# A change to a kernel

A Trainium2 kernel in raw Bass for eight cores. Each change is traced through the code before it is run; then its result is given, and at the end why.

## The inputs

From the reference program:

~~~python
D_MODEL = 2048
BATCH = 1
SEQ = 256
DEPTH = 1
CHUNK = 64
SSD_EXPAND = 2
SSD_D_INNER = SSD_EXPAND * D_MODEL
SSD_HEAD_DIM = 64
SSD_HEADS = SSD_D_INNER // SSD_HEAD_DIM
SSD_GROUPS = 8
SSD_HEADS_PER_GROUP = SSD_HEADS // SSD_GROUPS
SSD_STATE = 128
SSD_CONV = 4
SSD_CONV_DIM = SSD_D_INNER + 2 * SSD_GROUPS * SSD_STATE
SSD_NORM_GROUP = SSD_D_INNER // SSD_GROUPS
ATT_HEAD_DIM = 64
ATT_Q_HEADS = D_MODEL // ATT_HEAD_DIM
ATT_KV_HEADS = 8
ATT_GROUP = ATT_Q_HEADS // ATT_KV_HEADS
ATT_Q_WIDTH = ATT_Q_HEADS * ATT_HEAD_DIM
ATT_KV_WIDTH = ATT_KV_HEADS * ATT_HEAD_DIM
ATT_WINDOW = 128
WINDOW_CHUNKS = ATT_WINDOW // CHUNK
ATT_SCALE = ATT_HEAD_DIM ** -0.5
FFN_HIDDEN = -(-8 * D_MODEL // (3 * 256)) * 256
DEEPNORM_ALPHA = (2 * DEPTH) ** 0.25
DEEPNORM_BETA = (8 * DEPTH) ** -0.25
LN_EPS = 1e-5
RMS_EPS = 1e-5
IN_WIDTHS = (SSD_D_INNER, SSD_CONV_DIM, SSD_HEADS, ATT_Q_WIDTH, ATT_KV_WIDTH, ATT_KV_WIDTH, D_MODEL, D_MODEL)
N_IN = int(sum(IN_WIDTHS))
def setup_inputs(seed: int = 0) -> dict:
    key = jax.random.key(seed)
    ks = jax.random.split(key, 24)
    def nrm(k, shape, scale):
        return jax.random.normal(k, shape, F32) * scale
    x = jax.random.normal(ks[0], (BATCH, SEQ, D_MODEL), F32)
    w_in = nrm(ks[1], (DEPTH, D_MODEL, N_IN), D_MODEL ** -0.5)
    conv_w = nrm(ks[2], (DEPTH, SSD_CONV, SSD_CONV_DIM), SSD_CONV ** -0.5)
    conv_b = nrm(ks[3], (DEPTH, SSD_CONV_DIM), 0.02)
    dt0 = jnp.exp(jax.random.uniform(ks[4], (DEPTH, SSD_HEADS), F32, math.log(1e-3), math.log(1e-1)))
    dt_bias = dt0 + jnp.log(-jnp.expm1(-dt0))
    a_log = jnp.log(jax.random.uniform(ks[5], (DEPTH, SSD_HEADS), F32, 1.0, 16.0))
    d_skip = 1.0 + nrm(ks[6], (DEPTH, SSD_HEADS), 0.02)
    ssd_norm_w = 1.0 + nrm(ks[7], (DEPTH, SSD_D_INNER), 0.02)
    sinks = nrm(ks[8], (DEPTH, ATT_Q_HEADS), 1.0)
    w_pa = nrm(ks[9], (DEPTH, SSD_D_INNER, D_MODEL), SSD_D_INNER ** -0.5)
    w_pb = nrm(ks[10], (DEPTH, ATT_Q_WIDTH, D_MODEL), ATT_Q_WIDTH ** -0.5)
    w_o = nrm(ks[11], (DEPTH, D_MODEL, D_MODEL), DEEPNORM_BETA * D_MODEL ** -0.5)
    ln1_g = 1.0 + nrm(ks[12], (DEPTH, D_MODEL), 0.02)
    ln1_b = nrm(ks[13], (DEPTH, D_MODEL), 0.02)
    w_gu = nrm(ks[14], (DEPTH, D_MODEL, 2 * FFN_HIDDEN), D_MODEL ** -0.5)
    w_down = nrm(ks[15], (DEPTH, FFN_HIDDEN, D_MODEL), DEEPNORM_BETA * FFN_HIDDEN ** -0.5)
    ln2_g = 1.0 + nrm(ks[16], (DEPTH, D_MODEL), 0.02)
    ln2_b = nrm(ks[17], (DEPTH, D_MODEL), 0.02)
    return {"x": x, "w_in": w_in, "conv_w": conv_w, "conv_b": conv_b, "dt_bias": dt_bias,
            "a_log": a_log, "d_skip": d_skip, "ssd_norm_w": ssd_norm_w, "sinks": sinks,
            "w_pa": w_pa, "w_pb": w_pb, "w_o": w_o, "ln1_g": ln1_g, "ln1_b": ln1_b,
            "w_gu": w_gu, "w_down": w_down, "ln2_g": ln2_g, "ln2_b": ln2_b}
def setup_inputs(seed=0):
    import zlib
    import numpy as np
    out = dict(_drawn_inputs(seed))
    spreads = {}
    factors = {'conv_b': 7.481,
     'd_skip': 8.0,
     'ssd_norm_w': 8.0,
     'sinks': 56.905,
     'ln1_g': 2.783,
     'ln1_b': 2.667,
     'ln2_g': 8.444,
     'ln2_b': 8.216,
     'w_pb': 2.898}
    for name, (base, spread) in spreads.items():
        noise = np.random.default_rng([zlib.crc32(name.encode()), seed]).standard_normal(out[name].shape)
        drawn = base * np.exp(spread * noise) if base else spread * noise
        out[name] = __import__('jax').numpy.asarray(drawn.astype(out[name].dtype))
    for name, factor in factors.items():
        out[name] = (out[name] * factor).astype(out[name].dtype)
    return out
~~~

## The kernel

This version passes the check below. Parts that the changes do not touch are left out, as marked.

~~~python
from contextlib import ExitStack
import numpy as np
import concourse.bass as bass
from concourse import mybir
F32 = mybir.dt.float32
F32R = mybir.dt.float32r
ACT = mybir.ActivationFunctionType
ALU = mybir.AluOpType
AX = mybir.AxisListType
P = 128
CORES = 8
D_MODEL = 2048
SEQ = 256
OWN = SEQ // CORES
QUADS = P // OWN
QUAD_W = D_MODEL // QUADS
SSD_INNER = 2 * D_MODEL
SSD_HEADS = 64
SSD_GROUPS = 8
GROUP_HEADS = SSD_HEADS // SSD_GROUPS
SSD_STATE = 128
HEAD_DIM = 64
GROUP_W = SSD_INNER // SSD_GROUPS
CONV_TAPS = 4
CONV_DIM = SSD_INNER + 2 * SSD_GROUPS * SSD_STATE
Q_HEADS = 32
KV_HEADS = 8
KV_PAIRS = KV_HEADS // 2
ATT_CHUNK = 64
KEYS = 2 * ATT_CHUNK
KV_WIDTH = KV_HEADS * HEAD_DIM
FFN_HIDDEN = -(-8 * D_MODEL // (3 * 256)) * 256
HIDDEN_Q = FFN_HIDDEN // QUADS
HIDDEN_ROUNDS = [512, 512, HIDDEN_Q - 1024]
ALPHA = 2 ** 0.25
ATT_SCALE = HEAD_DIM ** -0.5
LN_EPS = 1e-5
RMS_EPS = 1e-5
Z_COL = 0
XS_COL = SSD_INNER
B_COL = XS_COL + SSD_INNER
C_COL = B_COL + SSD_GROUPS * SSD_STATE
DT_COL = Z_COL + SSD_INNER + CONV_DIM
Q_COL = DT_COL + SSD_HEADS
K_COL = Q_COL + Q_HEADS * HEAD_DIM
V_COL = K_COL + KV_WIDTH
GA_COL = V_COL + KV_WIDTH
GB_COL = GA_COL + D_MODEL
KT = D_MODEL // P
KT_H = FFN_HIDDEN // P
H_BLOCKS = HIDDEN_Q // P
CHUNK = 2048
RING = 10 * CHUNK
LOAD = 2 * CHUNK
LANDINGS = 12
TAIL = 15
IN_FLIGHT = 2 * LOAD
TURNS = 3
FEATS = 6
HALF = CHUNK // 2
DT_HALF = (KT // 2 + 1) * SSD_HEADS
REACH = CONV_TAPS - 1
FIRST_LIGHTS = 6
LIGHTS_PER_GROUP = 12
W_Q, W_Z0, W_Z1, W_GA, W_GB, W_PB, W_PA, W_O, W_GU, W_DOWN = 0, 1, 2, 3, 4, 5, 6, 7, 8, 14
WIDE_TILES = [KT] * 6 + [2 * KT, KT] + [KT] * 6 + [KT_H + 1]
K_PAST, K_WIN, K_QSUM, K_SEL, K_KEYS = 0, 128, 256, 384, 512
K_TRI, K_CAUSAL, K_DIAG, K_VALID = 640, 672, 736, 768
K_WIDTH = 770
F_CONV = 0
F_BIAS = F_CONV + SSD_GROUPS * FEATS * CONV_TAPS
F_NORM = F_BIAS + SSD_GROUPS * FEATS
F_WIDTH = F_NORM + 2 * KT
PACK = K_WIDTH + F_WIDTH + KT * (REACH + OWN)
R_DT, R_ALOG, R_SKIP = KV_HEADS, KV_HEADS + SSD_HEADS, KV_HEADS + 2 * SSD_HEADS
R_SMALL = KV_HEADS + 3 * SSD_HEADS
def schedule():
    steps, count = [], {"chunk": 0, "turn": 0}
    def add(kind, *details, chunk=False, turns=0):
        c = t = None
        if chunk:
            c = count["chunk"]
            count["chunk"] += 1
        if turns:
            t = count["turn"]
            count["turn"] += turns
        steps.append((kind, c, t, details))
    wide = [(w, k) for w, n in enumerate(WIDE_TILES) for k in range(n)]
    at = [0]
    def lights(n):
        for w, k in wide[at[0]:at[0] + n]:
            add("wide", w, k, chunk=True)
        at[0] += n
# ... lines 94 to 142 left out
            lights(upto - LIGHTS_PER_GROUP * f // FEATS)
    rest = W_PA * KT + KT - at[0]
    for f in range(3):
        for kind, details, turns in extra[SSD_GROUPS, f]:
            add(kind, *details, turns=turns)
        lights(rest // 3 if f < 2 else rest - 2 * (rest // 3))
    lights(KT)
    add("merge", turns=1)
    add("ln_params", turns=4)
    lights(KT)
    add("norm", 0, turns=2)
    add("x1_turn", turns=1)
    for r in range(len(HIDDEN_ROUNDS)):
        lights(2 * KT)
        add("h_turn", r, turns=1)
    lights(KT_H + 1)
    add("norm", 1, turns=2)
    assert at[0] == len(wide)
    return steps
def chunk_cols(kind, details):
    if kind == "dt":
        return 2 * DT_HALF
    if kind == "wide":
        w, k = details
        if W_GU <= w < W_DOWN:
            return QUADS * HIDDEN_ROUNDS[(w - W_GU) // 2]
        if w == W_DOWN and k >= KT_H - 1:
            return HALF
    return CHUNK
def load_plan(chunk_steps):
    cols = [chunk_cols(kind, details) for kind, c, t, details in chunk_steps]
    total = len(cols)
    lone = {total - 3, total - 2, total - 1}
    loads, held, chunk, at, begin = [], [], 0, 0, 0
    while chunk < total:
        ring, most = RING, LOAD
        end = chunk + 1
        while (chunk not in lone and end < total and end not in lone and sum(cols[chunk:end + 1]) <= most):
            end += 1
        width = sum(cols[chunk:end])
        if at + width > ring:
            at = 0
        free = max([last for lo, hi, last in held if lo < at + width and hi > at], default=0)
        loads.append((chunk, end, at, width, free, begin))
        held.append((at, at + width, end))
        begin += P * width
        at += width
        chunk = end
    places = []
    for n, (first, end, at, width, free, begin) in enumerate(loads):
        assert n < LANDINGS or free >= loads[n - LANDINGS][1]
        for c in range(first, end):
            places.append((n, at + sum(cols[first:c]), cols[c]))
    return loads, places
def hybrid_trunk(nc, a, out):
    steps = schedule()
    turn_of = {(kind,) + details: t for kind, c, t, details in steps if t is not None}
    chunk_steps = [s for s in steps if s[1] is not None]
    chunk_of = {(kind,) + details: c for kind, c, t, details in chunk_steps}
    loads, places = load_plan(chunk_steps)
    with ExitStack() as ctx:
        def sem(name):
            return ctx.enter_context(nc.semaphore(name))
        place = [(nc.sbuf_base + 63) // 64 * 64]
        def sbuf(name, *shape, dtype=F32, at=None):
            size = 4 * int(np.prod(shape))
            offset = place[0] if at is None else at[0]
            (place if at is None else at)[0] = offset + (size + 31) // 32 * 32
            assert offset + size <= nc.sbuf_usable_end, name
            return nc.alloc_sbuf_tensor_at(name + "_sb", [P, *shape], dtype, offset=offset)
# ... lines 213 to 222 left out
        cst, feat = pack[:, 0:K_WIDTH], pack[:, K_WIDTH:K_WIDTH + F_WIDTH]
# ... lines 224 to 226 left out
        after = sbuf("after", P)
        alpha_eye = sbuf("alpha_eye", P)
        rows = sbuf("rows", R_SMALL)
# ... lines 230 to 274 left out
        x1 = sbuf("x1", QUAD_W, at=mixer_only)
        x1_t = sbuf("x1_t", QUADS, P, at=mixer_only)
        gate_h = sbuf("gate_h", 512, at=mixer_only)
        hidden = sbuf("hidden", HIDDEN_Q, at=mixer_only)
        hidden_t = sbuf("hidden_t", H_BLOCKS, P, at=mixer_only)
        assert mixer_only[0] <= mixer_end
        quad_halves = sbuf("quad_halves", nc.vector.BN_STATS_DIM)
        quad_stat = sbuf("quad_stat", nc.vector.BN_AGGR_DIM)
        row_stat = sbuf("row_stat", 2)
        quad_dev = sbuf("quad_dev", 1)
        ln_rstd = sbuf("ln_rstd", 1)
        sqrt_warm = sbuf("sqrt_warm", 1)
        wide_ps = ctx.enter_context(nc.psum_tensor("wide_ps", [P, 2, 512], F32))
        tall_ps = ctx.enter_context(nc.psum_tensor("tall_ps", [P, 2, 512], F32))
        turn_ps = ctx.enter_context(nc.psum_tensor("turn_ps", [P, TURNS, 512], F32))
        y_ps = ctx.enter_context(nc.psum_tensor("y_ps", [P, 512], F32))[:]
        sinks = small[:, 0:KV_HEADS]
        dt_bias, a_log, d_skip = (small[:, o:o + SSD_HEADS] for o in (R_DT, R_ALOG, R_SKIP))
        rows_landed, consts_landed, params_landed = sem("rows_landed"), sem("consts_landed"), sem("params_landed")
# ... lines 294 to 298 left out
        chunk_used = sem("chunk_used")
        wide_taken = [sem(f"wide_taken{n}") for n in range(2)]
        kv_taken = sem("kv_taken")
        turn_done = sem("turn_done")
        turn_taken = [sem(f"turn_taken{n}") for n in range(TURNS)]
# ... lines 304 to 307 left out
        alog_exp, sp_arg, sp_exp, steps_ready = sem("alog_exp"), sem("sp_arg"), sem("sp_exp"), sem("steps_ready")
        own_terms_ready, seg_ready, decay_ready = sem("own_terms_ready"), sem("seg_ready"), sem("decay_ready")
        mix_ready, y_done, y_taken = sem("mix_ready"), sem("y_done"), sem("y_taken")
        y_var, y_sqrt, y_normed = sem("y_var"), sem("y_sqrt"), sem("y_normed")
        shifted, exp_done, prob_ready = sem("shifted"), sem("exp_done"), sem("prob_ready")
        merge_ready = sem("merge_ready")
        ln_quad, ln_dev, ln_sqrt = sem("ln_quad"), sem("ln_dev"), sem("ln_sqrt")
        warm_set = sem("warm_set")
        pool_step, consts_made = sem("pool_step"), sem("consts_made")
        ln_out = sem("ln_out")
        out_stored = sem("out_stored")
        dve_step = sem("dve_step")
        def wait_chunk(eng, c):
            eng.wait_ge(chunk_used, c + 1)
        def wait_landed(eng, n):
            eng.wait_ge(load_landed[n % LANDINGS], 16 * (n // LANDINGS + 1))
        def weights_of(c):
            n, at, width = places[c]
            return ring[:, at:at + width]
        def wait_wide(eng, w):
            wait_chunk(eng, chunk_of["wide", w, WIDE_TILES[w] - 1])
        def wait_turn(eng, t):
            eng.wait_ge(turn_done, t + 1)
        def wait_turn_taken(eng, t):
            eng.wait_ge(turn_taken[t % TURNS], t // TURNS + 1)
        def wait_wide_taken(eng, w):
            eng.wait_ge(wide_taken[w % 2], w // 2 + 1)
        def turn(t):
            return turn_ps[:, t % TURNS, :]
        def wide(w):
            return wide_ps[:, w % 2, :]
        split_chunks = [s for s in chunk_steps if s[0] in ("dt", "kv") or s[0] == "tall" and s[3][1] != 1]
        split_index = {(kind,) + details: n for n, (kind, c, t, details) in enumerate(split_chunks)}
        def half_columns(kind, m):
            n = DT_HALF if kind == "dt" else HALF
            return slice(n * m, n * (m + 1))
        def wait_half_free(eng, index, m):
            if index and m == 0:
                eng.wait_ge(half_used, index)
            elif index:
                wait_chunk(eng, split_chunks[index - 1][1])
        def hidden_round(r):
            return sum(HIDDEN_ROUNDS[:r]), HIDDEN_ROUNDS[r]
        block = ctx.enter_context(nc.Block())
        @block.sync
        def _(sp_eng):
            sp_eng.dma_start(rows[0:QUADS], a["rows"]).then_inc(rows_landed, 16)
            sp_eng.dma_start(pack[:], a["pack"]).then_inc(consts_landed, 16)
            params = places[chunk_of["wide", W_PA, 0]][0]
            for n, (first, end, at, width, free, begin) in enumerate(loads):
                if free:
                    sp_eng.wait_ge(chunk_used, free)
                if first >= len(places) - TAIL:
                    wait_landed(sp_eng, max(m for m in range(n - 1) if sum(loads[i][3] for i in range(m, n + 1)) > IN_FLIGHT))
                src = a["weights"][begin:begin + P * width].rearrange("(p c) -> p c", p=P)
                sp_eng.dma_start(ring[:, at:at + width], src).then_inc(load_landed[n % LANDINGS], 16)
                if n == 0:
                    sp_eng.dma_start(x_raw[:].rearrange("p n k t -> p (n k t)"), a["x_win"]).then_inc(x_landed, 16)
                if n == params:
                    sp_eng.dma_start(ln_rows[0:QUADS], a["ln_rows"]).then_inc(params_landed, 16)
            for n in range(2):
                cols = slice(QUAD_W // 2 * n, QUAD_W // 2 * (n + 1))
                sp_eng.wait_ge(ln_out, 2 + n)
                sp_eng.dma_start(out[:, cols], res[:, cols]).then_inc(out_stored, 16)
            sp_eng.wait_ge(out_stored, 32)
        @block.gpsimd
        def _(pool):
            nc.gpsimd.memset(ones[:], 1.0).then_inc(pool_step, 1)
            nc.gpsimd.memset(alpha_eye[:], ALPHA).then_inc(pool_step, 1)
            nc.gpsimd.memset(kz[:], 0.0).then_inc(kz_zeroed, 1)
            nc.gpsimd.memset(sqrt_warm[:], 1.0).then_inc(warm_set, 1)
            pool.wait_ge(pool_step, 2)
            nc.gpsimd.affine_select(ident[:], ones[:], [[-1, P]], ALU.is_equal, 0.0, base=0, channel_multiplier=1
                                    ).then_inc(consts_made, 1)
            nc.gpsimd.affine_select(after[:], ones[:], [[-1, P]], ALU.is_gt, 0.0, base=0, channel_multiplier=1
                                    ).then_inc(consts_made, 1)
            nc.gpsimd.affine_select(alpha_eye[:], alpha_eye[:], [[-1, P]], ALU.is_equal, 0.0, base=0, channel_multiplier=1
                                    ).then_inc(consts_made, 1)
        @block.tensor
        def _(pe):
            def begin_turn(t):
                if t >= TURNS:
                    wait_turn_taken(pe, t - TURNS)
            def chunk_here(c):
                wait_landed(pe, places[c][0])
                return weights_of(c)
            def turn_tiles(t, tiles):
                begin_turn(t)
                for n, tile in enumerate(tiles):
                    mm = pe.transpose(turn(t)[:, P * n:P * n + P], tile, ident[:])
                mm.then_inc(turn_done, 1)
            def stationary(w, k):
                if w < W_PB:
                    return x_own[:, k, REACH:REACH + OWN]
                if w == W_PB:
                    src, n = yatt_t, k
                elif w == W_PA:
                    return y_t[:, k // KT, k % KT, :]
                else:
                    src, n = (merged_t if w == W_O else x1_t if w < W_DOWN else hidden_t), k
                return src[:, n // QUADS, OWN * (n % QUADS):OWN * (n % QUADS) + OWN]
            def wide_chunk(c, w, k):
                last = k == WIDE_TILES[w] - 1
                if k == 0 and w >= 2:
                    wait_wide_taken(pe, w - 2)
                if w == W_PB and k == 0:
                    for u in range(2):
                        wait_turn_taken(pe, turn_of["attend", u])
                if w == W_PA and k % KT == 0:
                    wait_turn_taken(pe, turn_of["y_turn", k // KT])
                if w == W_O and k == 0:
                    wait_turn_taken(pe, turn_of["merge",])
                if w == W_GU and k == 0:
                    wait_turn_taken(pe, turn_of["x1_turn",])
                if w == W_DOWN and k == 0:
                    for r in range(len(HIDDEN_ROUNDS)):
                        wait_turn_taken(pe, turn_of["h_turn", r])
                residual = w in (W_O, W_DOWN)
                if k == 0 and w == W_O:
                    for j in range(QUADS):
                        for b in range(QUADS):
                            pe.matmul(wide(w)[OWN * j:OWN * j + OWN, P * b:P * b + P], x_own[:, QUADS * j + b, REACH:REACH + OWN],
                                      alpha_eye[:], start=b == 0, stop=False, skip_group_check=True)
                elif k == 0 and w == W_DOWN:
                    for j in range(QUADS):
                        pe.matmul(wide(w)[OWN * j:OWN * j + OWN, :], alpha_eye[:, OWN * j:OWN * (j + 1)], x1[:],
                                  start=True, stop=False)
                n = HIDDEN_ROUNDS[(w - W_GU) // 2] if W_GU <= w < W_DOWN else QUAD_W
                first = 0
                if w == W_DOWN and k >= KT_H - 1:
                    n = QUAD_W // 2
                    first, k = n * (k - KT_H + 1), KT_H - 1
                weights = chunk_here(c)
                for j in range(QUADS):
                    mm = pe.matmul(wide(w)[OWN * j:OWN * j + OWN, first:first + n], stationary(w, k), weights[:, n * j:n * j + n],
                                   start=k == 0 and not residual, stop=last, skip_group_check=w == W_O)
                mm.then_inc(chunk_used, 1)
            def split_half(m, *chunk):
                done = 2 * split_index[chunk] + m + 1
                pe.wait_ge(hi_done, done)
                pe.wait_ge(lo_done, done)
                return w_hi[:, m, :], w_lo[:, m, :]
            def split_products(bank, step, *chunk):
                for m in range(2):
# ... lines 452 to 459 left out
                    if m == 0:
                        mm.then_inc(half_used, 1)
                mm.then_inc(chunk_used, 1)
            def tall_chunk(c, g, f):
                n = FEATS * g + f
                if n < 2:
                    pe.wait_ge(kv_taken, n + 1)
                else:
                    pe.wait_ge(proj_taken, n - 1)
                bank = tall_ps[:, n % 2, :]
                if f == 1:
                    weights = chunk_here(c)
                    for k in range(KT):
                        mm = pe.matmul(bank[:, 0:3 * (REACH + OWN)], weights[:, P * k:P * k + P],
                                       x_own[:, k:k + 1, :].to_broadcast([P, 3, REACH + OWN]),
                                       start=k == 0, stop=k == KT - 1)
                    mm.then_inc(chunk_used, 1)
                    return
                split_products(bank, P, "tall", g, f)
            pe.wait_ge(rows_landed, 16)
            pe.wait_ge(consts_landed, 16)
            for kind, c, t, details in steps:
# ... lines 482 to 501 left out
                elif kind == "kv":
                    for m in range(2):
# ... lines 504 to 511 left out
                        if m == 0:
                            mm.then_inc(half_used, 1)
                    mm.then_inc(chunk_used, 1)
                elif kind == "decay_sums":
                    pe.wait_ge(steps_ready, 1)
# ... lines 517 to 519 left out
                    pe.matmul(turn(t)[:, SSD_HEADS:2 * SSD_HEADS], cst[:, K_WIN:K_WIN + P], nda[:, 1, :], start=True, stop=True
                              ).then_inc(turn_done, 1)
                elif kind == "k_turn":
                    pe.wait_ge(kv_taken, 1)
                    turn_tiles(t, [k_tm[:, P * n:P * n + P] for n in range(KV_PAIRS)])
                elif kind == "tall":
                    tall_chunk(c, *details)
                elif kind == "wide":
                    wide_chunk(c, *details)
                elif kind == "decay":
                    pe.wait_ge(own_terms_ready, details[0] + 1)
                    begin_turn(t)
                    pe.matmul(turn(t)[:, 0:GROUP_HEADS * OWN], ones[:], own_terms[:].rearrange("p h l -> p (h l)"),
                              start=True, stop=True).then_inc(turn_done, 1)
                elif kind == "scores_cb":
                    g = details[0]
                    pe.wait_ge(conv_act, FEATS * g + 2)
                    begin_turn(t)
                    for m in range(2):
                        mm = pe.matmul(turn(t)[:, OWN * m:OWN * m + OWN], b_act[:, g % 2, P * m:P * m + P], c_act[:, g % 2, :],
                                       start=True, stop=True)
                    mm.then_inc(turn_done, 1)
                elif kind == "x_turn":
                    g, f = details
# ... lines 544 to 565 left out
                elif kind == "scores":
# ... lines 567 to 570 left out
                    for n in range(4):
                        pair, odd = divmod(4 * u + n, 2)
                        mm = pe.matmul(turn(t)[:, KEYS * n:KEYS * n + KEYS], q_t[:, pair, :], kz[:, odd, pair, :],
                                       start=True, stop=True)
                    mm.then_inc(turn_done, 1)
                elif kind == "p_turn":
                    u = details[0]
                    pe.wait_ge(prob_ready, u + 1)
                    turn_tiles(t, [prob[:, 4 * u + n, :] for n in range(4)])
                elif kind == "attend":
                    u = details[0]
                    wait_turn_taken(pe, turn_of["p_turn", u])
                    begin_turn(t)
                    for n in range(4):
                        pair = (4 * u + n) // 2
                        mm = pe.matmul(turn(t)[:, P * n:P * n + P], v_tm[:, P * pair:P * pair + P], prob_t[:, 4 * u + n, :],
                                       start=True, stop=True)
                    mm.then_inc(turn_done, 1)
                elif kind == "merge":
                    pe.wait_ge(merge_ready, 1)
                    turn_tiles(t, [merged[:, P * n:P * n + P] for n in range(QUADS)])
                elif kind == "norm":
                    n = details[0]
                    for u, (ready, stat) in enumerate(((ln_quad, quad_stat), (ln_dev, quad_dev))):
                        pe.wait_ge(ready, n + 1)
                        begin_turn(t + u)
                        pe.matmul(turn(t + u)[:, 0:2 - u], cst[:, K_QSUM:K_QSUM + P], stat[:], start=True, stop=True
                                  ).then_inc(turn_done, 1)
                elif kind == "x1_turn":
                    pe.wait_ge(ln_out, 1)
                    turn_tiles(t, [x1[:, P * n:P * n + P] for n in range(QUADS)])
                elif kind == "h_turn":
                    lo, size = hidden_round(details[0])
                    wait_wide_taken(pe, W_GU + 2 * details[0] + 1)
                    turn_tiles(t, [hidden[:, lo + P * n:lo + P * n + P] for n in range(size // P)])
        @block.scalar
        def _(act):
            A = nc.scalar.activation
            for kind, c, t, details in steps:
                if kind == "small":
                    wait_turn(act, t)
                    A(small[:], turn(t)[:, 0:R_SMALL], ACT.Copy).then_inc(turn_taken[t % TURNS], 1)
                    wait_turn_taken(act, t)
                    A(exp_alog[:], a_log, ACT.Exp).then_inc(alog_exp, 1)
                elif kind == "x_split":
# ... lines 616 to 618 left out
                elif kind in ("dt_split", "kv_split", "tall_split"):
                    chunk = (kind.removesuffix("_split"),) + details
                    weights, index = weights_of(chunk_of[chunk]), split_index[chunk]
                    wait_landed(act, places[chunk_of[chunk]][0])
                    if index == 0:
                        act.wait_ge(x_lo_done, 2)
# ... lines 625 to 683 left out
                elif kind == "p_turn":
                    u = details[0]
                    wait_turn(act, t)
                    A(prob_t[:, 4 * u:4 * u + 4, :].rearrange("p a t -> p (a t)"), turn(t), ACT.Copy
                      ).then_inc(turn_taken[t % TURNS], 1)
                elif kind == "attend":
                    u = details[0]
# ... lines 691 to 693 left out
                    A(yatt_t[HEAD_DIM:P, 2 * u:2 * u + 2, :], o[HEAD_DIM:P, 1], ACT.Copy
                      ).then_inc(turn_taken[t % TURNS], 1)
                elif kind in ("merge", "x1_turn"):
                    wait_turn(act, t)
                    dst = merged_t if kind == "merge" else x1_t
                    A(dst[:].rearrange("p a t -> p (a t)"), turn(t), ACT.Copy).then_inc(turn_taken[t % TURNS], 1)
                elif kind == "norm":
                    if details[0] == 0:
                        act.wait_ge(warm_set, 1)
                    A(sqrt_warm[:], sqrt_warm[:], ACT.Sqrt)
                    wait_turn_taken(act, t + 1)
                    A(ln_rstd[:], ln_rstd[:], ACT.Sqrt).then_inc(ln_sqrt, 1)
                elif kind == "h_turn":
                    lo, size = hidden_round(details[0])
                    wait_turn(act, t)
                    A(hidden_t[:, lo // P:(lo + size) // P, :].rearrange("p a t -> p (a t)"), turn(t)[:, 0:size], ACT.Copy
                      ).then_inc(turn_taken[t % TURNS], 1)
                elif kind == "wide" and details[1] == WIDE_TILES[details[0]] - 1:
                    w = details[0]
                    if w == W_Q:
                        wait_wide(act, w)
                        A(q_sb[:], wide(w), ACT.Copy, scale=ATT_SCALE).then_inc(wide_taken[w % 2], 1)
                    elif w in (W_Z0, W_Z1):
                        wait_wide(act, w)
                        A(z_act[:, w - W_Z0, :], wide(w), ACT.Silu).then_inc(wide_taken[w % 2], 1)
                    elif w in (W_GA, W_GB):
                        wait_wide(act, w)
                        A((gate_a if w == W_GA else gate_b)[:], wide(w), ACT.Sigmoid).then_inc(wide_taken[w % 2], 1)
                    elif W_GU <= w < W_DOWN and (w - W_GU) % 2 == 0:
                        wait_wide(act, w)
# ... lines 724 to 728 left out
        def _(dve):
            V = nc.vector
            stepped = [0]
            def link(ins):
                ins.then_inc(dve_step, 1)
                stepped[0] += 1
                dve.wait_ge(dve_step, stepped[0])
            def heads(v, g):
                return v[:, :, GROUP_HEADS * g:GROUP_HEADS * g + GROUP_HEADS].unsqueeze(3).to_broadcast([P, 2, GROUP_HEADS, OWN])
# ... lines 738 to 794 left out
            def shift_scores(u, t):
                half = slice(4 * u, 4 * u + 4)
                wait_turn(dve, t)
                keys = cst[:, K_KEYS:K_KEYS + KEYS].unsqueeze(1).to_broadcast([P, 4, KEYS])
                V.tensor_tensor(prob[:, half, :], turn(t).rearrange("p (a s) -> p a s", a=4), keys, ALU.add
                                ).then_inc(turn_taken[t % TURNS], 1)
                wait_turn_taken(dve, t)
                link(V.tensor_reduce(peak[:, half], prob[:, half, :], AX.X, ALU.max))
                link(V.tensor_tensor(peak[:, half], peak[:, half], sinks[:, half], ALU.max))
                link(V.tensor_tensor(sink_d[:, half], sinks[:, half], peak[:, half], ALU.subtract))
                V.tensor_tensor(prob[:, half, :], prob[:, half, :], peak[:, half].unsqueeze(2).to_broadcast([P, 4, KEYS]), ALU.subtract
                                ).then_inc(shifted, 1)
            def normalize(u):
                half = slice(4 * u, 4 * u + 4)
                dve.wait_ge(exp_done, u + 1)
                link(V.tensor_reduce(denom[:, half], prob[:, half, :], AX.X, ALU.add))
                link(V.tensor_tensor(denom[:, half], denom[:, half], sink_d[:, half], ALU.add))
                link(V.reciprocal(denom[:, half], denom[:, half]))
                V.tensor_tensor(prob[:, half, :], prob[:, half, :], denom[:, half].unsqueeze(2).to_broadcast([P, 4, KEYS]), ALU.mult
                                ).then_inc(prob_ready, 1)
            def layer_norm(n, t):
                w = W_O if n == 0 else W_DOWN
                wait_wide(dve, w)
                wait_turn_taken(dve, turn_of["ln_params",] + 3)
                link(V.bn_stats(quad_halves[:], wide(w)))
                V.bn_aggr(quad_stat[:], quad_halves[:]).then_inc(ln_quad, 1)
                wait_turn(dve, t)
                V.tensor_copy(row_stat[:], turn(t)[:, 0:2]).then_inc(turn_taken[t % TURNS], 1)
                wait_turn_taken(dve, t)
                link(V.tensor_tensor(quad_dev[:], quad_stat[:, 0:1], row_stat[:, 0:1], ALU.subtract))
                V.tensor_tensor(quad_dev[:], quad_dev[:], quad_dev[:], ALU.mult).then_inc(ln_dev, 1)
                V.scalar_tensor_tensor(res[:], wide(w), row_stat[:, 0:1], ln_par[:, 2 * n, :], ALU.subtract, ALU.mult
                                       ).then_inc(wide_taken[w % 2], 1)
                wait_wide_taken(dve, w)
                wait_turn(dve, t + 1)
                V.scalar_tensor_tensor(ln_rstd[:], turn(t + 1)[:, 0:1], LN_EPS, row_stat[:, 1:2], ALU.add, ALU.add
                                       ).then_inc(turn_taken[(t + 1) % TURNS], 1)
                dve.wait_ge(ln_sqrt, n + 1)
                link(V.reciprocal(ln_rstd[:], ln_rstd[:]))
                dst, parts = (x1, 1) if n == 0 else (res, 2)
                for h in range(parts):
                    cols = slice(QUAD_W // parts * h, QUAD_W // parts * (h + 1))
                    V.scalar_tensor_tensor(dst[:, cols], res[:, cols], ln_rstd[:], ln_par[:, 2 * n + 1, cols], ALU.mult, ALU.add
                                           ).then_inc(ln_out, 1)
            dve.wait_ge(consts_landed, 16)
            for kind, c, t, details in steps:
                if kind == "dt_sum":
# ... lines 842 to 941 left out
                elif kind == "wide" and details[1] == WIDE_TILES[details[0]] - 1:
# ... lines 943 to 947 left out
                    elif w == W_PA:
                        wait_wide(dve, w)
                        wait_wide_taken(dve, W_GA)
                        wait_wide_taken(dve, W_PB)
                        V.tensor_tensor(merged[:], gate_a[:], wide(w), ALU.mult).then_inc(wide_taken[w % 2], 1)
                        wait_wide_taken(dve, w)
                        V.tensor_tensor(merged[:], merged[:], gate_b[:], ALU.add).then_inc(merge_ready, 1)
# ... lines 955 to 960 left out
def constants(core):
    s, l = np.arange(P)[:, None], np.arange(P)[None, :]
    own = np.arange(OWN)[None, :]
    cst = np.zeros((P, K_WIDTH), np.float32)
    first = (core * OWN // ATT_CHUNK + 1) * ATT_CHUNK - SEQ
    own0 = core * OWN - first - P
    cst[:, K_PAST:K_PAST + P] = np.where(s < own0, 1.0, 0.0) + 0 * l
    cst[:, K_WIN:K_WIN + P] = np.where(l < own0, (s > l) & (s < own0), -1.0 * ((s >= own0) & (s <= l)))
    cst[:, K_QSUM:K_QSUM + P] = np.where(s % OWN == l % OWN, 1.0 / QUADS, 0.0)
    cst[:QUADS, K_SEL:K_SEL + P] = s[:QUADS] == l // OWN
    cst[:, K_KEYS:K_KEYS + KEYS] = np.where(np.arange(KEYS) + first + SEQ - KEYS >= 0, 0.0, -1e30)
    cst[:, K_TRI:K_TRI + OWN] = (s >= own0) & (s - own0 <= own)
    cst[:, K_CAUSAL:K_CAUSAL + OWN] = 1.0
    cst[:, K_CAUSAL + OWN:K_CAUSAL + 2 * OWN] = s - own0 <= own
    cst[:, K_DIAG:K_DIAG + OWN] = s - own0 == own
# ... lines 976 to 978 left out
def kernel(**inputs):
# ... lines 980 to 983 left out
    def row_tiles(w):
        return w.reshape(-1, P, w.shape[1])
    def quad_rows(w, blocks):
        return w.reshape(QUADS, blocks, P, -1).transpose(1, 0, 2, 3).reshape(QUADS * blocks, P, -1)
    def tall(g):
        starts = [B_COL + P * g, C_COL + P * g] + [XS_COL + GROUP_W * g + P * f for f in range(4)]
        return np.stack([row_tiles(w_in[:, o:o + P]).transpose(1, 0, 2).reshape(P, -1) for o in starts])
# ... lines 991 to 996 left out
    def gu_round(lo, size):
        return np.stack([quad_rows(gu[:, up, :, lo:lo + size].reshape(D_MODEL, -1), QUADS) for up in range(2)])
# ... lines 999 to 1005 left out
    w_down = quad_rows(v["w_down"], H_BLOCKS)
    w_dt = row_tiles(w_in[:, DT_COL:Q_COL]).transpose(1, 0, 2).reshape(P, -1)
    parts = {
# ... lines 1009 to 1011 left out
        "w_wide": np.stack([row_tiles(w) for w in wides]),
        "w_pb": w_pb,
        "w_pa": np.concatenate([quad_rows(v["w_pa"][n * D_MODEL:(n + 1) * D_MODEL], 4) for n in range(2)]),
        "w_o": quad_rows(v["w_o"], QUADS),
        "w_gu": np.stack([gu_round(512 * r, 512) for r in range(2)]),
        "w_gu_last": gu_round(1024, HIDDEN_ROUNDS[2]),
        "w_down": w_down[:-1],
        "w_down_last": w_down[-1].reshape(P, QUADS, 2, -1).transpose(2, 0, 1, 3).reshape(2, P, -1),
    }
    def chunk_weights(kind, details):
        if kind == "dt":
            return parts["w_dt"]
        if kind == "kv":
            return parts["w_kv"][details[0]]
        if kind == "tall":
            return parts["w_tall"][details[0], details[1]]
        w, k = details
        if w < W_PB:
            return parts["w_wide"][w, k]
        if w == W_PB:
            return parts["w_pb"][k]
        if w == W_PA:
            return parts["w_pa"][k]
        if w == W_O:
            return parts["w_o"][k]
        if w == W_DOWN:
            return parts["w_down"][k] if k < KT_H - 1 else parts["w_down_last"][k - KT_H + 1]
        r, up = divmod(w - W_GU, 2)
        return parts["w_gu"][r, up, k] if r < 2 else parts["w_gu_last"][up, k]
    chunk_steps = [s for s in schedule() if s[1] is not None]
    weights = []
    for first, end, *rest in load_plan(chunk_steps)[0]:
        block = [chunk_weights(kind, details) for kind, c, t, details in chunk_steps[first:end]]
        weights.append(np.concatenate(block, axis=1).reshape(-1))
# ... lines 1046 to 1053 left out
    def columns(tokens):
        return np.ascontiguousarray(tokens.T.reshape(KT, P, -1).transpose(1, 0, 2))
    maps = []
    for core in range(CORES):
# ... lines 1058 to 1066 left out
    args = {n: nc.dram_tensor(n, w.shape, mybir.dt.from_np(w.dtype), kind="ExternalInput").ap() for n, w in maps[0].items()}
    out = nc.dram_tensor("out", (P, QUAD_W), F32, kind="ExternalOutput").ap()
    hybrid_trunk(nc, args, out)
    got = run_bass_kernel_spmd(nc, maps, core_ids=list(range(CORES)))
    rows = [r["out"].reshape(QUADS, OWN, QUAD_W).transpose(1, 0, 2).reshape(OWN, D_MODEL) for r in got.results]
    return np.concatenate(rows)[None]
~~~

## The check

Each version is built for the chip and then run in the instruction-level simulator with its race detector on. The run must end, and the outputs must be finite and agree with the reference within bounds. A version can fail by a data race, a semaphore race, a deadlock, NaN or inf, wrong values, a read of memory that it has not written, or a refusal by the build. The simulator fills memory that was never written with NaN and refuses most reads of bytes that still belong to an earlier tile.

## Change 1, to the kernel above

~~~diff
--- before.py
+++ after.py
@@ -53,6 +53,7 @@
 RING = 10 * CHUNK
 LOAD = 2 * CHUNK
 LANDINGS = 12
+TUPLES = 6
 TAIL = 15
 IN_FLIGHT = 2 * LOAD
 TURNS = 3
@@ -63,10 +64,11 @@
 FIRST_LIGHTS = 6
 LIGHTS_PER_GROUP = 12
 W_Q, W_Z0, W_Z1, W_GA, W_GB, W_PB, W_PA, W_O, W_GU, W_DOWN = 0, 1, 2, 3, 4, 5, 6, 7, 8, 14
-WIDE_TILES = [KT] * 6 + [2 * KT, KT] + [KT] * 6 + [KT_H + 1]
-K_PAST, K_WIN, K_QSUM, K_SEL, K_KEYS = 0, 128, 256, 384, 512
-K_TRI, K_CAUSAL, K_DIAG, K_VALID = 640, 672, 736, 768
-K_WIDTH = 770
+LAST_COLS = [256, 128, 128]
+WIDE_TILES = [KT] * 6 + [2 * KT, KT] + [KT] * 6 + [KT_H + len(LAST_COLS) - 1]
+K_PAST, K_WIN, K_SAME, K_SEL, K_KEYS = 0, 128, 256, 384, 512
+K_TRI, K_CAUSAL, K_DIAG, K_VALID, K_QUAD = 640, 672, 736, 768, 770
+K_WIDTH = 774
 F_CONV = 0
 F_BIAS = F_CONV + SSD_GROUPS * FEATS * CONV_TAPS
 F_NORM = F_BIAS + SSD_GROUPS * FEATS
@@ -146,17 +148,23 @@
         for kind, details, turns in extra[SSD_GROUPS, f]:
             add(kind, *details, turns=turns)
         lights(rest // 3 if f < 2 else rest - 2 * (rest // 3))
+    lights(KT // 2)
+    add("ln_params", turns=4)
+    lights(KT // 4)
+    add("residual", W_O)
+    lights(KT // 4)
+    add("merge", turns=1)
     lights(KT)
-    add("merge", turns=1)
-    add("ln_params", turns=4)
-    lights(KT)
-    add("norm", 0, turns=2)
+    add("norm", 0, turns=1)
     add("x1_turn", turns=1)
     for r in range(len(HIDDEN_ROUNDS)):
-        lights(2 * KT)
+        lights(KT + KT // 2)
+        if r == len(HIDDEN_ROUNDS) - 1:
+            add("residual", W_DOWN)
+        lights(KT // 2)
         add("h_turn", r, turns=1)
-    lights(KT_H + 1)
-    add("norm", 1, turns=2)
+    lights(WIDE_TILES[W_DOWN])
+    add("norm", 1, turns=1)
     assert at[0] == len(wide)
     return steps
 def chunk_cols(kind, details):
@@ -167,12 +175,12 @@
         if W_GU <= w < W_DOWN:
             return QUADS * HIDDEN_ROUNDS[(w - W_GU) // 2]
         if w == W_DOWN and k >= KT_H - 1:
-            return HALF
+            return QUADS * LAST_COLS[k - KT_H + 1]
     return CHUNK
 def load_plan(chunk_steps):
     cols = [chunk_cols(kind, details) for kind, c, t, details in chunk_steps]
     total = len(cols)
-    lone = {total - 3, total - 2, total - 1}
+    lone = set(range(total - len(LAST_COLS) - 1, total))
     loads, held, chunk, at, begin = [], [], 0, 0, 0
     while chunk < total:
         ring, most = RING, LOAD
@@ -278,10 +286,10 @@
         hidden = sbuf("hidden", HIDDEN_Q, at=mixer_only)
         hidden_t = sbuf("hidden_t", H_BLOCKS, P, at=mixer_only)
         assert mixer_only[0] <= mixer_end
-        quad_halves = sbuf("quad_halves", nc.vector.BN_STATS_DIM)
-        quad_stat = sbuf("quad_stat", nc.vector.BN_AGGR_DIM)
+        quad_tuples = sbuf("quad_tuples", TUPLES)
+        quad_spread = sbuf("quad_spread", QUADS * TUPLES)
         row_stat = sbuf("row_stat", 2)
-        quad_dev = sbuf("quad_dev", 1)
+        ln_eps = sbuf("ln_eps", 1)
         ln_rstd = sbuf("ln_rstd", 1)
         sqrt_warm = sbuf("sqrt_warm", 1)
         wide_ps = ctx.enter_context(nc.psum_tensor("wide_ps", [P, 2, 512], F32))
@@ -311,7 +319,7 @@
         y_var, y_sqrt, y_normed = sem("y_var"), sem("y_sqrt"), sem("y_normed")
         shifted, exp_done, prob_ready = sem("shifted"), sem("exp_done"), sem("prob_ready")
         merge_ready = sem("merge_ready")
-        ln_quad, ln_dev, ln_sqrt = sem("ln_quad"), sem("ln_dev"), sem("ln_sqrt")
+        ln_quad, ln_sqrt = sem("ln_quad"), sem("ln_sqrt")
         warm_set = sem("warm_set")
         pool_step, consts_made = sem("pool_step"), sem("consts_made")
         ln_out = sem("ln_out")
@@ -351,14 +359,11 @@
         block = ctx.enter_context(nc.Block())
         @block.sync
         def _(sp_eng):
-            sp_eng.dma_start(rows[0:QUADS], a["rows"]).then_inc(rows_landed, 16)
             sp_eng.dma_start(pack[:], a["pack"]).then_inc(consts_landed, 16)
             params = places[chunk_of["wide", W_PA, 0]][0]
             for n, (first, end, at, width, free, begin) in enumerate(loads):
                 if free:
                     sp_eng.wait_ge(chunk_used, free)
-                if first >= len(places) - TAIL:
-                    wait_landed(sp_eng, max(m for m in range(n - 1) if sum(loads[i][3] for i in range(m, n + 1)) > IN_FLIGHT))
                 src = a["weights"][begin:begin + P * width].rearrange("(p c) -> p c", p=P)
                 sp_eng.dma_start(ring[:, at:at + width], src).then_inc(load_landed[n % LANDINGS], 16)
                 if n == 0:
@@ -375,7 +380,8 @@
             nc.gpsimd.memset(ones[:], 1.0).then_inc(pool_step, 1)
             nc.gpsimd.memset(alpha_eye[:], ALPHA).then_inc(pool_step, 1)
             nc.gpsimd.memset(kz[:], 0.0).then_inc(kz_zeroed, 1)
-            nc.gpsimd.memset(sqrt_warm[:], 1.0).then_inc(warm_set, 1)
+            nc.gpsimd.memset(sqrt_warm[:], 1.0)
+            nc.gpsimd.memset(ln_eps[:], LN_EPS).then_inc(warm_set, 1)
             pool.wait_ge(pool_step, 2)
             nc.gpsimd.affine_select(ident[:], ones[:], [[-1, P]], ALU.is_equal, 0.0, base=0, channel_multiplier=1
                                     ).then_inc(consts_made, 1)
@@ -407,8 +413,8 @@
                     src, n = (merged_t if w == W_O else x1_t if w < W_DOWN else hidden_t), k
                 return src[:, n // QUADS, OWN * (n % QUADS):OWN * (n % QUADS) + OWN]
             def wide_chunk(c, w, k):
-                last = k == WIDE_TILES[w] - 1
-                if k == 0 and w >= 2:
+                last = k == WIDE_TILES[w] - 1 or w == W_DOWN and k >= KT_H - 1
+                if k == 0 and w >= 2 and w not in (W_O, W_DOWN):
                     wait_wide_taken(pe, w - 2)
                 if w == W_PB and k == 0:
                     for u in range(2):
@@ -422,26 +428,28 @@
                 if w == W_DOWN and k == 0:
                     for r in range(len(HIDDEN_ROUNDS)):
                         wait_turn_taken(pe, turn_of["h_turn", r])
-                residual = w in (W_O, W_DOWN)
-                if k == 0 and w == W_O:
+                begun = w in (W_O, W_DOWN)
+                n = HIDDEN_ROUNDS[(w - W_GU) // 2] if W_GU <= w < W_DOWN else QUAD_W
+                first = 0
+                if w == W_DOWN and k >= KT_H - 1:
+                    piece = k - KT_H + 1
+                    first, n, k = sum(LAST_COLS[:piece]), LAST_COLS[piece], KT_H - 1
+                weights = chunk_here(c)
+                for j in range(QUADS):
+                    mm = pe.matmul(wide(w)[OWN * j:OWN * j + OWN, first:first + n], stationary(w, k), weights[:, n * j:n * j + n],
+                                   start=k == 0 and not begun, stop=last, skip_group_check=begun)
+                mm.then_inc(chunk_used, 1)
+            def residual(w):
+                wait_wide_taken(pe, w - 2)
+                if w == W_O:
                     for j in range(QUADS):
                         for b in range(QUADS):
                             pe.matmul(wide(w)[OWN * j:OWN * j + OWN, P * b:P * b + P], x_own[:, QUADS * j + b, REACH:REACH + OWN],
                                       alpha_eye[:], start=b == 0, stop=False, skip_group_check=True)
-                elif k == 0 and w == W_DOWN:
+                else:
                     for j in range(QUADS):
                         pe.matmul(wide(w)[OWN * j:OWN * j + OWN, :], alpha_eye[:, OWN * j:OWN * (j + 1)], x1[:],
-                                  start=True, stop=False)
-                n = HIDDEN_ROUNDS[(w - W_GU) // 2] if W_GU <= w < W_DOWN else QUAD_W
-                first = 0
-                if w == W_DOWN and k >= KT_H - 1:
-                    n = QUAD_W // 2
-                    first, k = n * (k - KT_H + 1), KT_H - 1
-                weights = chunk_here(c)
-                for j in range(QUADS):
-                    mm = pe.matmul(wide(w)[OWN * j:OWN * j + OWN, first:first + n], stationary(w, k), weights[:, n * j:n * j + n],
-                                   start=k == 0 and not residual, stop=last, skip_group_check=w == W_O)
-                mm.then_inc(chunk_used, 1)
+                                  start=True, stop=False, skip_group_check=True)
             def split_half(m, *chunk):
                 done = 2 * split_index[chunk] + m + 1
                 pe.wait_ge(hi_done, done)
@@ -526,6 +534,8 @@
                     tall_chunk(c, *details)
                 elif kind == "wide":
                     wide_chunk(c, *details)
+                elif kind == "residual":
+                    residual(*details)
                 elif kind == "decay":
                     pe.wait_ge(own_terms_ready, details[0] + 1)
                     begin_turn(t)
@@ -591,11 +601,10 @@
                     turn_tiles(t, [merged[:, P * n:P * n + P] for n in range(QUADS)])
                 elif kind == "norm":
                     n = details[0]
-                    for u, (ready, stat) in enumerate(((ln_quad, quad_stat), (ln_dev, quad_dev))):
-                        pe.wait_ge(ready, n + 1)
-                        begin_turn(t + u)
-                        pe.matmul(turn(t + u)[:, 0:2 - u], cst[:, K_QSUM:K_QSUM + P], stat[:], start=True, stop=True
-                                  ).then_inc(turn_done, 1)
+                    pe.wait_ge(ln_quad, n + 1)
+                    begin_turn(t)
+                    pe.matmul(turn(t)[:, 0:QUADS * TUPLES], cst[:, K_SAME:K_SAME + P], quad_spread[:], start=True, stop=True
+                              ).then_inc(turn_done, 1)
                 elif kind == "x1_turn":
                     pe.wait_ge(ln_out, 1)
                     turn_tiles(t, [x1[:, P * n:P * n + P] for n in range(QUADS)])
@@ -606,6 +615,7 @@
         @block.scalar
         def _(act):
             A = nc.scalar.activation
+            act.dma_start(rows[0:QUADS], a["rows"]).then_inc(rows_landed, 16)
             for kind, c, t, details in steps:
                 if kind == "small":
                     wait_turn(act, t)
@@ -701,8 +711,8 @@
                     if details[0] == 0:
                         act.wait_ge(warm_set, 1)
                     A(sqrt_warm[:], sqrt_warm[:], ACT.Sqrt)
-                    wait_turn_taken(act, t + 1)
-                    A(ln_rstd[:], ln_rstd[:], ACT.Sqrt).then_inc(ln_sqrt, 1)
+                    wait_turn_taken(act, t)
+                    A(ln_rstd[:], row_stat[:, 1:2], ACT.Sqrt, bias=ln_eps[:]).then_inc(ln_sqrt, 1)
                 elif kind == "h_turn":
                     lo, size = hidden_round(details[0])
                     wait_turn(act, t)
@@ -814,21 +824,21 @@
                                 ).then_inc(prob_ready, 1)
             def layer_norm(n, t):
                 w = W_O if n == 0 else W_DOWN
+                wait_turn_taken(dve, turn_of["ln_params",] + 3)
+                dve.wait_ge(consts_landed, 16)
                 wait_wide(dve, w)
-                wait_turn_taken(dve, turn_of["ln_params",] + 3)
-                link(V.bn_stats(quad_halves[:], wide(w)))
-                V.bn_aggr(quad_stat[:], quad_halves[:]).then_inc(ln_quad, 1)
+                link(V.bn_stats(quad_tuples[:], wide(w)))
+                shape = [P, QUADS, TUPLES]
+                tuples = quad_tuples[:].unsqueeze(1).to_broadcast(shape)
+                quad = cst[:, K_QUAD:K_QUAD + QUADS].unsqueeze(2).to_broadcast(shape)
+                V.tensor_tensor(quad_spread[:].rearrange("p (q s) -> p q s", q=QUADS), tuples, quad, ALU.mult
+                                ).then_inc(ln_quad, 1)
                 wait_turn(dve, t)
-                V.tensor_copy(row_stat[:], turn(t)[:, 0:2]).then_inc(turn_taken[t % TURNS], 1)
+                V.bn_aggr(row_stat[:], turn(t)[:, 0:QUADS * TUPLES]).then_inc(turn_taken[t % TURNS], 1)
                 wait_turn_taken(dve, t)
-                link(V.tensor_tensor(quad_dev[:], quad_stat[:, 0:1], row_stat[:, 0:1], ALU.subtract))
-                V.tensor_tensor(quad_dev[:], quad_dev[:], quad_dev[:], ALU.mult).then_inc(ln_dev, 1)
                 V.scalar_tensor_tensor(res[:], wide(w), row_stat[:, 0:1], ln_par[:, 2 * n, :], ALU.subtract, ALU.mult
                                        ).then_inc(wide_taken[w % 2], 1)
                 wait_wide_taken(dve, w)
-                wait_turn(dve, t + 1)
-                V.scalar_tensor_tensor(ln_rstd[:], turn(t + 1)[:, 0:1], LN_EPS, row_stat[:, 1:2], ALU.add, ALU.add
-                                       ).then_inc(turn_taken[(t + 1) % TURNS], 1)
                 dve.wait_ge(ln_sqrt, n + 1)
                 link(V.reciprocal(ln_rstd[:], ln_rstd[:]))
                 dst, parts = (x1, 1) if n == 0 else (res, 2)
@@ -966,7 +976,8 @@
     own0 = core * OWN - first - P
     cst[:, K_PAST:K_PAST + P] = np.where(s < own0, 1.0, 0.0) + 0 * l
     cst[:, K_WIN:K_WIN + P] = np.where(l < own0, (s > l) & (s < own0), -1.0 * ((s >= own0) & (s <= l)))
-    cst[:, K_QSUM:K_QSUM + P] = np.where(s % OWN == l % OWN, 1.0 / QUADS, 0.0)
+    cst[:, K_SAME:K_SAME + P] = s % OWN == l % OWN
+    cst[:, K_QUAD:K_QUAD + QUADS] = s // OWN == l[:, :QUADS]
     cst[:QUADS, K_SEL:K_SEL + P] = s[:QUADS] == l // OWN
     cst[:, K_KEYS:K_KEYS + KEYS] = np.where(np.arange(KEYS) + first + SEQ - KEYS >= 0, 0.0, -1e30)
     cst[:, K_TRI:K_TRI + OWN] = (s >= own0) & (s - own0 <= own)
@@ -1015,8 +1026,6 @@
         "w_o": quad_rows(v["w_o"], QUADS),
         "w_gu": np.stack([gu_round(512 * r, 512) for r in range(2)]),
         "w_gu_last": gu_round(1024, HIDDEN_ROUNDS[2]),
-        "w_down": w_down[:-1],
-        "w_down_last": w_down[-1].reshape(P, QUADS, 2, -1).transpose(2, 0, 1, 3).reshape(2, P, -1),
     }
     def chunk_weights(kind, details):
         if kind == "dt":
@@ -1035,7 +1044,9 @@
         if w == W_O:
             return parts["w_o"][k]
         if w == W_DOWN:
-            return parts["w_down"][k] if k < KT_H - 1 else parts["w_down_last"][k - KT_H + 1]
+            piece = max(k - KT_H + 1, 0)
+            cols = slice(sum(LAST_COLS[:piece]), sum(LAST_COLS[:piece + 1])) if k >= KT_H - 1 else slice(None)
+            return w_down[k - piece].reshape(P, QUADS, -1)[:, :, cols].reshape(P, -1)
         r, up = divmod(w - W_GU, 2)
         return parts["w_gu"][r, up, k] if r < 2 else parts["w_gu_last"][up, k]
     chunk_steps = [s for s in schedule() if s[1] is not None]
~~~

### Trace

1. Hunks in order.
 - `TUPLES = 6`, `LAST_COLS = [256, 128, 128]`. `WIDE_TILES[W_DOWN]` goes from 45 to 46. `K_QSUM` becomes `K_SAME`, `K_QUAD` is columns 770 to 773, `K_WIDTH` 774.
 - `schedule`: `ln_params` before `merge`, new `residual` steps, `norm` takes one turn.
 - `chunk_cols` and `lone`: a last row tile in three pieces.
 - Buffers: `quad_tuples`, `quad_spread`, `ln_eps` in; `quad_halves`, `quad_stat`, `quad_dev` out, and with them the semaphore `ln_dev`.
 - SP: `rows` load and tail throttle gone. Pool: `warm_set` moves to the `ln_eps` memset.
 - PE: `residual(w)` split out, new `last`, one matmul in `norm`.
 - ACT: issues `rows`; sqrt reads `row_stat` with bias `ln_eps`.
 - DVE: statistics tuples spread and aggregated from PSUM.
 - Host: `cst`, `w_down` slices.

2. Counts. FFN_HIDDEN is 22 * 256 = 5632, so KT_H = 44 and `WIDE_TILES[14]` = 46, k = 0..45. For k = 43, 44, 45 the pieces are 0, 1, 2, with `first` 0, 256, 384 and n 256, 128, 128, together 512. Chunk widths are 1024, 512, 512, equal to `QUADS * LAST_COLS[...]`. The host uses `w_down[k - piece]` = `w_down[43]` each time, with slices 0:256, 256:384, 384:512 of each quad. The PE reads `weights[:, n * j:n * j + n]`, the same layout. For k < 43, `piece` is 0 and `slice(None)` keeps 2048. Stationary index 43 reads block 10 of 11, columns 96:128. All agree.

3. Ring and throttle. Does removing the `IN_FLIGHT` wait let two loads share a landing semaphore? Load n and n-12 share one. The plan asserts `free >= loads[n - LANDINGS][1]`, and SP still waits `chunk_used` >= `free`, so load n-12 was consumed and hence landed. Could the new tail break the assert? Loads of 4096 columns go 5 to a lap of 20480; the 1536-wide pairs are 3072, 6 to a lap. The tail adds four lone loads (2048, 1024, 512, 512), each over bytes of the previous lap, fewer than 12 loads back. The overwritten bytes are protected by the same `free` wait. The removed wait paced transfers only. Closed.

4. Steps order. `rest` ends at 112 tiles, i.e. W_PA k = 15 done. Then 8 + 4 + 4 = 16 tiles end W_PA at k = 31, then `merge`, then 16 tiles of W_O. The DVE merge for W_PA sits at the last W_PA tile, before `merge`, so `merge_ready` does not wait on a later step of its own queue.

5. `ln_params` earlier. Its four turns T..T+3 now precede merge at T+4 and norm at T+5. `turn_done` counts in PE order and each bank's next writer waits on its previous taker through `begin_turn`. SP queues `ln_rows` after the load holding W_PA tile 0, which the PE has already consumed. The `ln_params` handlers and the placement of `ln_par` are left out; nothing printed shows a conflict.

6. `residual(W_O)`: w = 7, bank 1. It runs after W_PA k = 27, while W_PA accumulates in bank 0. It waits `wide_taken[1]` >= 3, i.e. w = 1, 3, 5 taken. W_PB's take is also what the DVE waits for before merging. Does `start` hurt W_PA's sum? The Trainium skill's PSUM page limits the clear to the written bank and quadrants; bank 0 is untouched. Quadrant j has start only at b = 0, and b = 1..3 find cleared bits and overwrite. W_O tiles then use start False and add. Closed.

7. `residual(W_DOWN)`: w = 14, bank 0. The final round gives 24 tiles: w = 12 complete, 8 of w = 13 in bank 1. The wait is `wide_taken[0]` >= 7, the take of w = 12; its ACT handler is at that tile's step, before this. `x1` was completed before `ln_out` 1, on which the PE waited in `x1_turn`. The remaining tiles of w = 13 stay in bank 1. No tile 14 wait is lost: `residual` holds it. `last` is true for k >= 43, start is false, so the pieces add to disjoint columns. `alpha_eye` is read slightly earlier than before; the PE wait on `consts_made` is in left-out lines.

8. Statistics. `bn_stats` writes 6 values per partition; `link` orders the next read. `quad_spread[p, 6q + s]` is the tuple where p // 32 == q, else 0. With `cst` true where p % 32 == m % 32, output row m, columns 6q..6q+5, is exactly quad q's tuple of that token. The sum has one nonzero term of weight 1. `bn_aggr` over 24 values combines four six-value tuples into mean and population variance, which matches the old mean of variances plus squared deviations. `row_stat` has 2 columns; the old code also used its two statistics columns through a 0:2 output. Operands: one PSUM fp32 input on VectorE, legal; both SBUF inputs of the product start at partition 0.

9. Hazards on these. `row_stat` is read by the DVE after `wait_turn_taken(dve, t)` and by ACT after `wait_turn_taken(act, t)`, where `bn_aggr` made that increment. For n = 1 its overwrite follows the DVE's earlier wait on `ln_sqrt` 1. `ln_rstd` in norm 1 follows `ln_out` 1 through x1_turn, the h_turns and the norm turn. `quad_spread` is rewritten only after `turn_done` of norm 0. `quad_tuples`: its reader carries `ln_quad`, observed through the same turn. Closed.

10. `norm` turns. PE, ACT and DVE all use t only; no t + 1 remains in the printed lines. x1_turn is in the next bank and waits `ln_out`, so `bn_aggr` does not meet a PE write.

11. Pool. Is `sqrt_warm` covered when only the `ln_eps` memset increments `warm_set`? The GPSIMD page says a core starts instruction N+1 only after its share of N, and completion needs all eight cores. So the completed second memset implies the first is done on every core. The warning there concerns a next Pool instruction reading another core's partitions, and no such read exists. The ScalarE reader waits `warm_set` >= 1, which only the second memset gives. How strictly the race detector models this is the remaining doubt.

12. `rows` on ACT: an HWDGE queue, plain copy, one writer, own semaphore, PE waits `rows_landed` 16. ACT's later work depends on it only through the PE. No cycle.

13. Constants and space. K_VALID is 768:770, so `K_QUAD` at 770 does not overlap. `feat` and the pack width follow `K_WIDTH`. Growth is about a hundred bytes. Most of the pack assembly is left out.

14. Weighing. No printed line gives a fault. The riskiest new accesses are the early `start` into the other wide bank, closed by `wait_wide_taken(pe, w - 2)` in `residual`, and ACT's read of `sqrt_warm`, closed by Pool queue order behind `warm_set`. The forecast is a pass, the lesser risk being a reported race on `sqrt_warm`.

Verdict before the run: it passes the check (chance of passing: 83 in 100).

### Result

The version passed the check.

## Why change 1 passed

A near version failed with a data race:

~~~text
PsumBankConflict: PSUM bank conflict (core 0): PE WRITE(wide_ps) and the earlier DVE READ(wide_ps) both use PSUM bank 0, partitions 0-31, and nothing orders them: the earlier instruction is DVE instruction #472 and engine PE is only synchronized with DVE instructions through #471.
Prior Instruction I-5950 : DVE BNStats wait:S[chunk_used]>=341 out=[dt.float32@quad_tuples_sb_110_set:[[18, 128], [1, 6]]] in=[dt.float32@wide_ps_set:[[1024, 128], [1, 256]]] 
[cut]
~~~

From that version to this one (the hunks that bear on the fault; 3 others are left out):

~~~diff
--- before.py
+++ after.py
@@ -828,21 +825,15 @@
             def layer_norm(n, t):
                 w = W_O if n == 0 else W_DOWN
-                pieces = norm_pieces(n)
-                cols = [QUAD_W] if n == 0 else LAST_COLS
                 wait_turn_taken(dve, turn_of["ln_params",] + 3)
                 dve.wait_ge(consts_landed, 16)
-                for piece in range(pieces):
-                    wait_chunk(dve, chunk_of["wide", w, WIDE_TILES[w] - pieces + piece])
-                    first = sum(cols[:piece])
-                    stats = V.bn_stats(quad_tuples[:, piece, :], wide(w)[:, first:first + cols[piece]])
-                    if piece == pieces - 1:
-                        link(stats)
-                shape = [P, QUADS, TUPLES * pieces]
-                tuples = quad_tuples[:, 0:pieces, :].rearrange("p a s -> p (a s)").unsqueeze(1).to_broadcast(shape)
+                wait_wide(dve, w)
+                link(V.bn_stats(quad_tuples[:], wide(w)))
+                shape = [P, QUADS, TUPLES]
+                tuples = quad_tuples[:].unsqueeze(1).to_broadcast(shape)
                 quad = cst[:, K_QUAD:K_QUAD + QUADS].unsqueeze(2).to_broadcast(shape)
-                V.tensor_tensor(quad_spread[:, 0:QUADS * TUPLES * pieces].rearrange("p (q s) -> p q s", q=QUADS), tuples, quad, ALU.mult
+                V.tensor_tensor(quad_spread[:].rearrange("p (q s) -> p q s", q=QUADS), tuples, quad, ALU.mult
                                 ).then_inc(ln_quad, 1)
                 wait_turn(dve, t)
-                V.bn_aggr(row_stat[:], turn(t)[:, 0:QUADS * TUPLES * pieces]).then_inc(turn_taken[t % TURNS], 1)
+                V.bn_aggr(row_stat[:], turn(t)[:, 0:QUADS * TUPLES]).then_inc(turn_taken[t % TURNS], 1)
                 wait_turn_taken(dve, t)
                 V.scalar_tensor_tensor(res[:], wide(w), row_stat[:, 0:1], ln_par[:, 2 * n, :], ALU.subtract, ALU.mult
~~~

The place most likely to break is `bn_stats` on W_DOWN. Its row tile 43 goes to the PE as three chunks of 256, 128 and 128 columns, all into `wide(14)`, PSUM bank 0, for every quadrant. In the passing version `wait_wide(dve, w)` waits for the last of the 46 chunks, so every PE write to that bank has completed before VectorE reads it. No later PE write uses the bank.

The near version instead waited with `wait_chunk(dve, chunk_of["wide", w, WIDE_TILES[w] - pieces + piece])`. It read 256 columns after `chunk_used>=341`, two chunks short of the last. Nothing made the PE wait for that read before its next pieces. The message names BNStats with a `[1, 256]` input and a PE write, both in bank 0, partitions 0-31. The PE instruction is not named; it is likely a matmul of the 128-column piece that follows.

The deciding rule is in the Trainium skill's PSUM page and in the message: two engines may not use one bank and quadrant unordered, and disjoint columns do not help. The page reports a hardware error and wrong data for such overlaps; neither version is shown run on a chip. For W_O the bank is 1, and the next writer, w = 9, waits for `wide_taken`.

The trace in hindsight. The forecast was right. Steps 6 to 9 carried it, settling the early residual sums, the tuple arithmetic and the reuse of the small buffers. The gap is the real hazard: step 7 says the pieces "add to disjoint columns", and step 8 takes up `bn_stats` without asking which chunk it waits for. `wait_wide(dve, w)` is never cited, and step 14 ranks other accesses as riskiest. Steps 5, 7 and 13 lean in part on left-out lines, as they state. The pass settles the step 11 doubt about how the detector treats `sqrt_warm`, for the simulator only.

To carry over. When a matmul's last tile is split into column pieces within one PSUM bank, check that every VectorE or ScalarE read of that bank waits for the last piece, not only for the piece whose columns it reads, or that the PE waits for that read before its next piece.
